# A change to a kernel

A Trainium2 kernel in Tile for eight cores. Each change is traced through the code before it is run; then its result is given, and at the end why.

## The inputs

From the reference program:

~~~python
D_MODEL = 1024
BATCH = 1
SEQ = 2048
DEPTH = 2
CTX_LEN = 256
GRID_W = 64
Q_BLOCK = 128
ROPE_THETA = 10000.0
EPS = 1e-6
A_HEAD_DIM = 128
A_HEADS = D_MODEL // (2 * A_HEAD_DIM)
A_KV_HEADS = A_HEADS // 2
A_WIDTH = A_HEADS * A_HEAD_DIM
A_KV_WIDTH = A_KV_HEADS * A_HEAD_DIM
B_HEAD_DIM = 64
B_HEADS = D_MODEL // (4 * B_HEAD_DIM)
B_QK_WIDTH = B_HEADS * 2 * B_HEAD_DIM
B_WIDTH = B_HEADS * 2 * B_HEAD_DIM
ATTN_WIDTH = A_WIDTH + B_WIDTH
KV_COLS = 2 * A_KV_WIDTH + B_QK_WIDTH + B_WIDTH
ATTN_IN_COLS = KV_COLS + A_WIDTH + B_QK_WIDTH + ATTN_WIDTH
F_GROUPS = 4
F_WIDTH = D_MODEL
F_GROUP_DIM = F_WIDTH // F_GROUPS
N_ATTN_LAYERS = (DEPTH + 1) // 2
N_FOURIER_LAYERS = DEPTH // 2
kernel_name = "hybrid_gqa_diffattn_fourier_dit"
_drawn_inputs = setup_float32
def setup_float32(seed: int = 0) -> dict:
    key = jax.random.key(0)
    ks = jax.random.split(key, 24)
    nrm = lambda k, shape: jax.random.normal(k, shape, dtype=jnp.float32)
    D = D_MODEL
    return {
        "x": nrm(ks[0], (BATCH, SEQ, D)),
        "c": nrm(ks[1], (BATCH, D)),
        "ctx": nrm(ks[2], (BATCH, CTX_LEN, D)),
        "c_ctx": nrm(ks[3], (D,)),
        "ada_w": nrm(ks[4], (DEPTH, D, 3 * D)) * (0.5 * D ** -0.5),
        "ada_b": nrm(ks[5], (DEPTH, 3 * D)) * 0.01,
        "norm_g": 1.0 + 0.02 * nrm(ks[6], (DEPTH, D)),
        "attn_in_w": nrm(ks[7], (N_ATTN_LAYERS, D, ATTN_IN_COLS)) * D ** -0.5,
        "attn_qn_g": 1.0 + 0.02 * nrm(ks[8], (N_ATTN_LAYERS, A_HEAD_DIM)),
        "attn_kn_g": 1.0 + 0.02 * nrm(ks[9], (N_ATTN_LAYERS, A_HEAD_DIM)),
        "lam_q1": 0.1 * nrm(ks[10], (N_ATTN_LAYERS, B_HEAD_DIM)),
        "lam_k1": 0.1 * nrm(ks[11], (N_ATTN_LAYERS, B_HEAD_DIM)),
        "lam_q2": 0.1 * nrm(ks[12], (N_ATTN_LAYERS, B_HEAD_DIM)),
        "lam_k2": 0.1 * nrm(ks[13], (N_ATTN_LAYERS, B_HEAD_DIM)),
        "attn_subln_g": 1.0 + 0.02 * nrm(ks[14], (N_ATTN_LAYERS, 2 * B_HEAD_DIM)),
        "attn_out_w": nrm(ks[15], (N_ATTN_LAYERS, ATTN_WIDTH, D)) * ATTN_WIDTH ** -0.5,
        "fourier_in_w": nrm(ks[16], (N_FOURIER_LAYERS, D, 2 * F_WIDTH)) * D ** -0.5,
        "fourier_out_w": nrm(ks[17], (N_FOURIER_LAYERS, F_WIDTH, D)) * F_WIDTH ** -0.5,
        "final_g": 1.0 + 0.02 * nrm(ks[18], (D,)),
    }
def setup_float32(seed=0):
    import zlib
    import numpy as np
    out = dict(_drawn_inputs(seed))
    spreads = {}
    factors = {'ctx': 4.33,
     'c_ctx': 2.81,
     'ada_b': 6.892,
     'norm_g': 8.0,
     'attn_qn_g': 8.0,
     'attn_kn_g': 8.0,
     'lam_q1': 64.0,
     'lam_k1': 4.906,
     'lam_q2': 64.0,
     'lam_k2': 43.656,
     'attn_subln_g': 31.72,
     'final_g': 8.408}
    for name, (base, spread) in spreads.items():
        noise = np.random.default_rng([zlib.crc32(name.encode()), seed]).standard_normal(out[name].shape)
        drawn = base * np.exp(spread * noise) if base else spread * noise
        out[name] = __import__('jax').numpy.asarray(drawn.astype(out[name].dtype))
    for name, factor in factors.items():
        out[name] = (out[name] * factor).astype(out[name].dtype)
    return out
def setup_inputs():
    return {k: jnp.asarray(v).astype(jnp.bfloat16) for k, v in setup_float32(0).items()}
~~~

## The kernel

This version passes the check below. Parts that the changes do not touch are left out, as marked.

~~~python
import ml_dtypes
import numpy as np
import concourse.bass as bass
import concourse.tile as tile
from concourse import mybir
from concourse.libnrt import get_dma_mask_from_physical, logical_to_physical_core_id
F32 = mybir.dt.float32
BF = mybir.dt.bfloat16
F16 = mybir.dt.float16
AF = mybir.ActivationFunctionType
OP = mybir.AluOpType
AX = mybir.AxisListType
ET = mybir.EngineType
N_CORES = 8
GROUPS = [list(range(8))]
D = 1024
SEQ = 2048
TOK = 256
EPS = 1e-6
ALL = ("core_a", "core_b", "hbm")
def input_shard_spec():
    return {
        "x": (None, ALL, None),
        "ctx": (None, ALL, None),
        "ada_w": (None, None, ALL),
        "ada_b": (None, ALL),
    }
def _rope_tables(dim):
    rows = np.repeat(np.arange(SEQ // 64, dtype=np.float32), 64)
    cols = np.tile(np.arange(64, dtype=np.float32), SEQ // 64)
    quarter = dim // 4
    inv = (10000.0 ** (-np.arange(quarter, dtype=np.float32) / quarter)).astype(np.float32)
    ang = np.stack([rows[:, None] * inv, cols[:, None] * inv], axis=1)
    c, s = np.cos(ang), np.sin(ang)
    C = np.stack([c, c], axis=2).reshape(SEQ, dim)
    S = np.stack([-s, s], axis=2).reshape(SEQ, dim)
    return C.astype(np.float32), S.astype(np.float32)
def _phys(logical):
    return int(logical_to_physical_core_id(logical, node_id_4=0, trn_type="TRN2"))
def _bf(a):
    return np.ascontiguousarray(a).astype(ml_dtypes.bfloat16)
def kernel(tc, ins, outs):
# ... lines 43 to 65 left out
    with contextlib.ExitStack() as es:
        pers = es.enter_context(tc.sbuf_pool(name="pers", bufs=1))
        work = es.enter_context(tc.sbuf_pool(name="work", bufs=2))
        dram = es.enter_context(tc.tile_pool(name="dramp", bufs=1, space=bass.MemoryType.DRAM))
        def T(shape, dt, name, pool=pers):
            return pool.tile(shape, dt, name=name)
# ... lines 72 to 79 left out
        ctx_sb = work.tile([32, D], BF, name="ctx_sb", bufs=1)
        nc.sync.dma_start(out=cvec[:, :, 0], in_=ins["c"][0, :].rearrange("(k p) -> p k", p=128))
        nc.scalar.dma_start(out=cvec[:, :, 1], in_=ins["c_ctx"][:].rearrange("(k p) -> p k", p=128))
        wpool_cm = tc.sbuf_pool(name="wproj", bufs=1)
        wpool = wpool_cm.__enter__()
        ada_w = [None, None]
        def load_ada(l):
            ada_w[l] = wpool.tile([128, 8, 384], BF, name="ada_w", tag="ada_w")
            nc.sync.dma_start(out=ada_w[l][:], in_=ins["ada_w"][l].rearrange("(k p) c -> p k c", p=128))
# ... lines 89 to 106 left out
        def wblock(parts):
            w = wpool.tile([128, 8, 512], BF, name="wblk", tag="wblk", bufs=5)
            o = 0
            for c0, n in parts:
                nc.sync.dma_start(
                    out=w[:, :, o : o + n], in_=w_in[0, :, c0 : c0 + n].rearrange("(k p) c -> p k c", p=128))
                o += n
            return w
        kvpool_cm = tc.sbuf_pool(name="kv", bufs=1, side="right")
        kvpool = kvpool_cm.__enter__()
        kT_all = kvpool.tile([128, 8, 6, 288], F16, name="kT_all")
        v_all = kvpool.tile([128, 8, 2, 6, 130], BF, name="v_all")
        vc_all = kvpool.tile([128, 2, 6, 130], BF, name="vc_all")
        kT_mine = wpool.tile([128, 6, 288], F16, name="kT_mine")
        v_mine = wpool.tile([128, 2, 6, 130], BF, name="v_mine")
        kcT = kvpool.tile([128, 6, 256], F16, name="kcT")
        vc_mine = wpool.tile([32, 6, 130], BF, name="vc_mine")
        vcD = dram.tile([256, 780], BF, name="vcD")
        qT = kvpool.tile([128, 8, 256], F16, name="qT")
# ... lines 126 to 130 left out
        def allgather(dst, src, pattern, stream):
            with tc.collective(replica_groups=GROUPS, shared_outs=[dst], sems=1, stream=stream) as cc:
                (s,) = cc.sems
                inc = cc.remote_dma_broadcast_einops(dst, src, remote_sem=s, repeat=pattern)
                cc.wait_inc(s, inc, acquire=[dst])
            return cc.last_trigger.ins
        def after_send(trigger):
            with tc.issue_after(trigger):
                return nc.gpsimd.memset(mark[:], 0.0).ins
        @contextlib.contextmanager
        def after(ins):
            traced = nc.cur_bb.bb.instructions
            n = len(traced)
            yield
            for i in traced[n:]:
                if "DMA" in type(i).__name__ and not "Remote" in type(i).__name__:
                    tc.add_manual_dep(
                        i, ins.name,
                        mybir.DependencyInfo(mybir.DependencyClass.Sync, mybir.DependencyReason.DATA))
        def alltoall(dst, src, stream):
            with tc.collective(replica_groups=GROUPS, shared_outs=[dst], sems=1, stream=stream) as cc:
                (s,) = cc.sems
                inc = cc.remote_dma_broadcast_einops(dst, src, remote_sem=s, rearrange="R p S f -> S p R f")
                cc.wait_inc(s, inc, acquire=[dst])
        def rstd_of(dst, ssq, p, n, scale):
            nc.gpsimd.tensor_scalar(dst, ssq, scale, EPS, op0=OP.mult, op1=OP.add)
            nc.gpsimd.tensor_tensor(dst, dst, mhalf[:p, :n], op=OP.pow)
        psS_cm = tc.psum_pool(name="psS", bufs=2)
        psS = psS_cm.__enter__()
        psA_cm = tc.psum_pool(name="psA", bufs=2)
        psA = psA_cm.__enter__()
        def big():
            return psA.tile([128, 512], F32, name="big", tag="big", bufs=4)
        def tp(dt=F16):
            return psA.tile([128, 8, 128], dt, name="tp", tag="tp", bufs=2)
# ... lines 166 to 170 left out
        modsD = [dram.tile([2, 3072], F32, name=f"modsD{l}") for l in range(2)]
        mods_mine = [T([2, 384], F32, f"mods_mine{l}") for l in range(2)]
        def ada(l):
            ps = big()
            for k in range(8):
                nc.tensor.matmul(ps[0:2, 0:384], silc[:, k, :], ada_w[l][:, k, :], start=k == 0, stop=k == 7)
            nc.vector.tensor_tensor(mods_mine[l][:], ps[0:2, 0:384], ada_b[:, l], op=OP.add)
            return allgather(modsD[l][:], mods_mine[l][:], "R p f -> S p (R f)", f"ada{l}")
        w_kB = wblock([(512, 512)])
        ada(0)
        hT = wpool.tile([128, 8, 288], F16, name="hT")
        ssx = T([128, 3], F32, "ssx")
        rsx = T([128, 3], F32, "rsx")
        xn = wpool.tile([128, 3, D], F16, name="xn", tag="xn")
        for t in range(3):
            src, p = (x_sb[:, t], 128) if t < 2 else (ctx_sb[:], 32)
            junk = work.tile([128, D], BF, name="junkb", bufs=1)
            nc.scalar.activation(junk[:p], src, AF.Square, accum_out=ssx[:p, t : t + 1])
            rstd_of(rsx[:p, t : t + 1], ssx[:p, t : t + 1], p, 1, 1.0 / D)
            nc.vector.tensor_scalar(xn[:p, t], src, rsx[:p, t : t + 1], None, op0=OP.mult)
        warm = psS.tile([128, 512], F32, name="warm", tag="S")
# ... lines 192 to 199 left out
        cT = psS.tile([128, 8, 32], F16, name="cT", tag="S")
# ... lines 201 to 205 left out
        for tab, gi, sc in ((tabq, 0, 128.0 ** -0.5), (tabk, 1, 1.0)):
# ... lines 207 to 222 left out
        def mod_cols(l, ncol):
            mr = T([32, 128], F32, f"mrows{l}")
            for q in range(2):
                last = nc.sync.dma_start(
                    out=mr[16 * q : 16 * q + 16, :], in_=modsD[l][q, 0:2048].rearrange("(a c) -> a c", c=128))
            ps = psS.tile([128, 512], F32, name="tpm", tag="S")
            nc.tensor.transpose(ps[:, 0:32], mr[:], ident32[0:32, 0:32])
            cols = T([128, 2, 8, 2], F32, f"cols{l}")
            v = ps[:, 0:32].rearrange("p (s a k) -> p a k s", s=2, a=2)
            nc.vector.tensor_copy(cols[:, 0], v[:, 0])
            for q in range(ncol):
                nc.vector.scalar_tensor_tensor(
                    cols[:, 1, :, q], v[:, 1, :, q], 1.0, ngc[:, l, :], op0=OP.add, op1=OP.mult
                )
            return cols, last.ins
# ... lines 238 to 252 left out
        for k in (0, 4, 1, 5, 2, 6, 3, 7):
            src = xT[k // 4].rearrange("p a b -> p (a b)")[:, (k % 4) * 256 : (k % 4 + 1) * 256]
            a, b = cols0[:, 1, k, 0:1], cols0[:, 0, k, 0:1]
            if k < 4:
                nc.vector.tensor_scalar(hT[:, k, 0:256], src, a, b, op0=OP.mult, op1=OP.add)
            else:
                nc.scalar.activation(hT[:, k, 0:256], src, AF.Identity, bias=b, scale=a)
        def proj(w, c0, n, t):
            p = 128 if t < 2 else 32
            ps = big()
            for k in range(8):
                nc.tensor.matmul(
                    ps[:p, 0:n], hT[:, k, t * 128 : t * 128 + p], w[:, k, c0 : c0 + n], start=k == 0, stop=k == 7)
            return ps
        NB = 4
        scr = wpool.tile([128, 3, 4, 128], F32, name="scr", tag="xn")
        def new_r16():
            return wpool.tile([128, 8, 128], F16, name="r16", tag="r16", bufs=5)
        def heads(ps, p, n):
            return ps[:p, 0 : n * 128].rearrange("p (h d) -> p h d", d=128)
        def part_B(r16, ps, p, t, tabB):
            pv = heads(ps, p, NB)
            if tabB is None:
                nc.vector.tensor_copy(r16[:p, :NB], pv)
                return
            t1 = scr[:, 0]
            t2 = scr[:, 1]
            nc.vector.tensor_tensor(
                t1.rearrange("p h (s d) -> p (h s) d", d=64),
                pv.rearrange("p h (s d) -> p (h s) d", d=64),
                tabB[:, t, 0].unsqueeze(1).to_broadcast([128, 2 * NB, 64]),
                op=OP.mult,
            )
            kb = pv.rearrange("p h (s a f q) -> p (h s) a f q", s=2, f=2, q=16)
            ob = t2.rearrange("p h (s a f q) -> p (h s) a f q", s=2, f=2, q=16)
            sb5 = tabB[:, t, 1].rearrange("p (a f q) -> p a f q", f=2, q=16)
            for f in range(2):
                nc.vector.tensor_tensor(
                    ob[:, :, :, f], kb[:, :, :, 1 - f],
                    sb5[:, :, f].unsqueeze(1).to_broadcast([128, 2 * NB, 2, 16]), op=OP.mult)
            nc.vector.tensor_tensor(r16[:, :NB], t1, t2, op=OP.add)
        def part_A(r16, ps, p, nA, t, tabA):
            pv = heads(ps, p, nA)
            kn = wpool.tile([128, 4, 128], F32, name="kn", tag="kn", bufs=2)
            ss = work.tile([128, 4], F32, name="ss")
            rs = work.tile([128, 4], F32, name="rs")
            junk = work.tile([128, 128], F32, name="junk2")
            for h in range(nA):
                nc.scalar.activation(junk[:p], pv[:, h], AF.Square, accum_out=ss[:p, h : h + 1])
            rstd_of(rs[:p, :nA], ss[:p, :nA], p, nA, 1.0 / 128)
            return lambda: part_A2(r16, pv, kn, rs, p, nA, t, tabA)
        def part_A2(r16, pv, kn, rs, p, nA, t, tabA):
            n = NB + nA
            if tabA is None:
                for h in range(nA):
                    nc.vector.scalar_tensor_tensor(
                        r16[:p, NB + h], pv[:, h], rs[:p, h : h + 1], gqk[:p, 1], op0=OP.mult, op1=OP.mult)
                return
            for h in range(nA):
                nc.scalar.activation(kn[:, h], pv[:, h], AF.Copy, scale=rs[:, h : h + 1])
            t1 = scr[:, 2]
            t2 = wpool.tile([128, 4, 128], F32, name="t2a", tag="t2a")
            nc.gpsimd.tensor_tensor(
                t1[:, :nA], kn[:, :nA], tabA[:, t, 0].unsqueeze(1).to_broadcast([128, nA, 128]), op=OP.mult
            )
            k5 = kn[:, :nA].rearrange("p h (a f q) -> p h a f q", f=2, q=32)
            o5 = t2[:, :nA].rearrange("p h (a f q) -> p h a f q", f=2, q=32)
            s5 = tabA[:, t, 1].rearrange("p (a f q) -> p a f q", f=2, q=32)
            for f in range(2):
                nc.gpsimd.tensor_tensor(
                    o5[:, :, :, f], k5[:, :, :, 1 - f],
                    s5[:, :, f].unsqueeze(1).to_broadcast([128, nA, 2, 32]), op=OP.mult)
            nc.gpsimd.tensor_tensor(r16[:, NB:n], t1[:, :nA], t2[:, :nA], op=OP.add)
        def transpose_heads(r16, p, h0, h1, dst):
            ps = tp(F16)
            for h in range(h0, h1):
                nc.tensor.transpose(ps[:, h, :p], r16[:p, h], ident16[:p, :p])
            nc.scalar.copy(dst[:, h0:h1], ps[:, h0:h1, :p])
        with tc.manual_schedule(engines={ET.PE, ET.Activation, ET.DVE}):
            kr = [new_r16() for t in range(3)]
            P3 = (128, 128, 32)
            def k_mm(t):
                part_B(kr[t], proj(w_kB, 0, 512, t), P3[t], t, tabkb if t < 2 else None)
                return part_A(kr[t], proj(w_A, 256, 256, t), P3[t], 2, t, tabk if t < 2 else None)
            def k_T(t, h0, h1):
                transpose_heads(kr[t], P3[t], h0, h1, kT_mine[:, :, t * 128 : t * 128 + P3[t]])
            def v_mm(t):
                dst = v_mine[:, t] if t < 2 else vc_mine[:]
                ps = proj(w_vB, 0, 512, t)
                nc.scalar.copy(dst[:, 0:4, 0:128], heads(ps, P3[t], 4))
                ps = proj(w_A, 0, 256, t)
                nc.vector.tensor_copy(dst[:, 4:6, 0:128], heads(ps, P3[t], 2))
            def mod_ctx():
                for k in range(8):
                    a, b = cols0[:, 1, k, 1:2], cols0[:, 0, k, 1:2]
                    nc.vector.tensor_scalar(hT[:, k, 256:288], cT[:, k], a, b, op0=OP.mult, op1=OP.add)
            def mm8(ps, w, t, k0=0, k1=8):
                for k in range(k0, k1):
                    nc.tensor.matmul(
                        ps[:], hT[:, k, t * 128 : (t + 1) * 128], w[:, k, :], start=k == 0, stop=k == 7)
            qr = [new_r16() for t in range(2)]
            def qB_mm(t):
                ps = psS.tile([128, 512], F32, name="qB", tag="S")
                mm8(ps, w_qB, t)
                part_B(qr[t], ps, 128, t, tabqb)
            rot0 = k_mm(0)
            mod_ctx()
            rot0()
            rot1 = k_mm(1)
            rot1()
            k_T(0, 0, 4)
            rot2 = k_mm(2)
            rot2()
            k_T(1, 0, 4)
            k_T(0, 4, 6)
            qB_mm(0)
            k_T(2, 0, 4)
            k_T(1, 4, 6)
            k_T(2, 4, 6)
            qB_mm(1)
            v_mm(0)
            v_mm(1)
            v_mm(2)
        allgather(kT_all[:].rearrange("p r h t -> p r (h t)"), kT_mine[:].rearrange("p h t -> p (h t)"),
                  "R p f -> S p R f", "k")
        nc.vector.tensor_copy(kcT[:].rearrange("p h (r t) -> p h r t", r=8),
                              kT_all[:, :, :, 256:288].rearrange("p r h t -> p h r t"))
        allgather(v_all[:].rearrange("p r t h d -> p r (t h d)"), v_mine[:].rearrange("p t h d -> p (t h d)"),
                  "R p f -> S p R f", "v")
        allgather(vcD[:], vc_mine[:].rearrange("p h d -> p (h d)"), "R p f -> S (R p) f", "vc")
        ada(1)
        nc.sync.dma_start(out=vc_all[:].rearrange("p t h d -> p t (h d)"),
                          in_=vcD[:].rearrange("(t p) f -> p t f", p=128))
        sublnf = T([128, 128], F32, "sublnf")
        nc.vector.tensor_scalar(sublnf[:], subg[:], 0.5 * (1.0 - 0.2), None, op0=OP.mult)
        gB = [(False, h, (h, h)) for h in range(4)]
        gA = [(True, 4 + j, (4 + 2 * j, 5 + 2 * j)) for j in range(2)]
        groups = [gB[0], gA[0], gB[1], gA[1], gB[2], gB[3]]
        def q_op(g, u, cols):
            isA, kv, qh = g
            if isA:
                return qT[:, qh[u], cols]
            return qT[64 * u : 64 * u + 64, qh[u], cols]
        def k_rows(g, u):
            return slice(0, 128) if g[0] else slice(64 * u, 64 * u + 64)
        mx_of, mrow_of = {}, {}
        def s_chunk(gi, t, ch, between=None):
            g = groups[gi]
            n = 512 if ch < 4 else 256
            if (gi, t) not in mx_of:
                mx_of[gi, t] = work.tile([128, 2, 5], F32, name="mx", bufs=6)
            pss = [psS.tile([128, 512], F32, name="S", tag="S") for u in range(2)]
            for u in range(2):
                r = k_rows(g, u)
                lhs = q_op(g, u, slice(t * 128, (t + 1) * 128))
                if ch < 4:
                    rhs = kT_all[r, 2 * ch : 2 * ch + 2, g[1], 0:256]
                else:
                    rhs = kcT[r, g[1], :]
                nc.tensor.matmul(pss[u][:, :n], lhs, rhs, start=True, stop=True)
            for u in range(2):
                nc.vector.tensor_reduce(mx_of[gi, t][:, u, ch : ch + 1], pss[u][:, :n], axis=AX.X, op=OP.max)
                if between:
                    between()
        mm_of = {}
        def m_max(gi, t):
            mm_of[gi, t] = work.tile([128, 2], BF, name="mm", bufs=4)
            nc.vector.tensor_reduce(mm_of[gi, t][:], mx_of[gi, t][:], axis=AX.X, op=OP.max)
        def m_rows(gi, t):
            ps = psS.tile([128, 2, 128], F32, name="mps", tag="S")
            for u in range(2):
                nc.tensor.matmul(
                    ps[:, u], mm_of[gi, t][:, u : u + 1].to_broadcast([128, 128]), identb[:], start=True, stop=True)
            if gi not in mrow_of:
                mrow_of[gi] = work.tile([128, 512], BF, name="mrow")
            nc.vector.tensor_scalar(
                mrow_of[gi][:].rearrange("p (u t c) -> p u t c", u=2, t=2)[:, :, t], ps[:], -1.0, None, op0=OP.mult)
        chunks = [(g, t, ch) for g in range(6) for t in range(2) for ch in range(5)]
        with tc.manual_schedule(engines={ET.PE, ET.Activation, ET.DVE}):
            qps = [None, None]
            gps = [None, None]
            qa2 = [None, None]
            def q_A(t, k0, k1):
                if k0 == 0:
                    qps[t] = big()
                mm8(qps[t], w_qA, t, k0, k1)
                if k1 == 8:
                    qa2[t] = part_A(qr[t], qps[t], 128, 4, t, tabq)
            def q_T(t, h0):
                transpose_heads(qr[t], 128, h0, h0 + 4, qT[:, :, t * 128 : (t + 1) * 128])
            def gate(t, half, k0, k1):
                cs = slice(512 * half, 512 * half + 512)
                if k0 == 0:
                    gps[t] = big()
                ps = gps[t]
                mm8(ps, w_g[half], t, k0, k1)
                if k1 == 8:
                    th = work.tile([128, 512], F32, name="junk")
                    nc.scalar.activation(th[:], ps[:], AF.Tanh, scale=0.5)
                    nc.scalar.copy(gs[:, t, cs], ps[:])
                    nc.gpsimd.tensor_tensor(th[:], th[:], gs[:, t, cs], op=OP.mult)
                    nc.gpsimd.tensor_tensor(gs[:, t, cs], gs[:, t, cs], th[:], op=OP.add)
                if half == 1 and k1 == 8:
                    gB_ = gs[:, t, 512:1024].rearrange("p (h d) -> p h d", d=128)
                    nc.gpsimd.tensor_tensor(
                        gB_, gB_, sublnf[:].unsqueeze(1).to_broadcast([128, 4, 128]), op=OP.mult)
            q_T(0, 0)
            fill = [lambda k=k: q_A(0, k, k + 2) for k in (0, 2, 4, 6)]
            fill += [lambda k=k: q_A(1, k, k + 2) for k in (0, 2, 4, 6)]
            fill[4] = lambda: (q_T(1, 0), q_A(1, 0, 2))
            fill[5] = lambda: (qa2[0](), q_A(1, 2, 4))
            for t in range(2):
                fill += [lambda t=t, h=h, k=k: gate(t, h, k, k + 2) for h in range(2) for k in (0, 2, 4, 6)]
            fill.insert(13, lambda: qa2[1]())
            fill.insert(19, lambda: q_T(0, 4))
            fill.insert(26, lambda: q_T(1, 4))
            def between():
                if fill:
                    fill.pop(0)()
            for c in chunks[:14]:
                s_chunk(*c, between=between)
                if c[0] == 0 and c[2] == 4:
                    m_max(0, c[1])
                    m_rows(0, c[1])
            while fill:
                between()
            cols1, _ = mod_cols(1, 1)
        lam2 = T([128, 2], F32, "lam2")
        lamj = T([128, 64], F32, "lamj")
        neglam = T([128, 1], F32, "neglam")
        for i in range(2):
            nc.vector.tensor_tensor_reduce(
                lamj[:], lamv[:, 2 * i], lamv[:, 2 * i + 1], 1.0, 0.0, OP.mult, OP.add, lam2[:, i : i + 1]
            )
        nc.scalar.activation(lam2[:], lam2[:], AF.Exp)
        nc.vector.scalar_tensor_tensor(neglam[:], lam2[:, 1:2], -0.2, lam2[:, 0:1], op0=OP.add, op1=OP.subtract)
        psA_cm.__exit__(None, None, None)
        wpool_cm.__exit__(None, None, None)
        w2_cm = tc.sbuf_pool(name="w2", bufs=1, reuse_waits="tile")
        w2 = w2_cm.__enter__()
        psB_cm = tc.psum_pool(name="psB", bufs=1, reuse_waits="tile")
        psB = psB_cm.__enter__()
        def k_tile(g, u, pr, i):
            r = k_rows(g, u)
            if pr < 8:
                return kT_all[r, pr, g[1], i * 128 : (i + 1) * 128]
            return kcT[r, g[1], i * 128 : (i + 1) * 128]
        def v_tile(g, pr, i):
            if pr < 8:
                return v_all[:, pr, i, g[1], 0:129]
            return vc_all[:, i, g[1], 0:129]
        st_of = {}
        def sel_round(gi, pr):
            g = groups[gi]
            mr = mrow_of[gi]
            ps = [psB.tile([128, 512], F32, name=f"ST{b}", tag=f"ST{b}", bufs=2) for b in range(2)]
            st_of[gi, pr] = ps
            for b in range(2):
                r = slice(64 * b, 64 * b + 64)
                rhs = mr[r, :] if g[0] else mr[r, b * 256 : (b + 1) * 256].unsqueeze(1).to_broadcast([64, 2, 256])
                nc.tensor.matmul(ps[b][:], selB[r], rhs, start=True, stop=False)
        def st_round(gi, pr):
            g = groups[gi]
            ps = st_of.pop((gi, pr))
            if g[0]:
                for i in range(2):
                    nc.tensor.matmul(
                        ps[i][:], k_tile(g, 0, pr, i), qT[:, g[2][0] : g[2][0] + 2, :].rearrange("p h t -> p (h t)"),
                        start=False, stop=True)
            else:
                for i in range(2):
                    for u in range(2):
                        nc.tensor.matmul(
                            ps[u][:, i * 256 : (i + 1) * 256], k_tile(g, u, pr, i), q_op(g, u, slice(0, 256)),
                            start=False, stop=i == 1)
            pt = [work.tile([128, 512], BF, name=f"PT{b}", bufs=4) for b in range(2)]
            for b in range(2):
                nc.scalar.activation(pt[b][:], ps[b][:], AF.Exp)
            return pt
        def pv_round(gi, pr, pt, U):
            g = groups[gi]
            for a in range(2):
                for b in range(2):
                    i, u = (a, b) if g[0] else (b, a)
                    for t in range(2):
                        nc.tensor.matmul(
                            U[u][:, t * 129 : (t + 1) * 129],
                            pt[a][:, b * 256 + t * 128 : b * 256 + (t + 1) * 128],
                            v_tile(g, pr, i),
                            start=pr == 0 and i == 0 and t == 0,
                            stop=pr == 8 and i == 1 and t == 1,
                        )
        def fold_gate(eng, w, l, k):
            return eng.tensor_tensor(w[:, k], w[:, k], gbc[:, l], op=OP.mult).ins
        def og_transpose(t, k0, k1, ps=None):
            if ps is None:
                ps = psS.tile([128, 8, 128], BF, name="ogp", tag="S")
            for k in range(k0, k1):
                nc.tensor.transpose(ps[:, k], og[:, t, k * 128 : (k + 1) * 128], identb[:])
            dst, src = ogT[:, k0:k1, t * 128 : (t + 1) * 128], ps[:, k0:k1]
            if t == 0:
                nc.vector.tensor_copy(dst, src)
            else:
                nc.scalar.copy(dst, src)
        def post_last(gi, U):
            c = 512 + groups[gi][1] * 128
            uv = [U[u][:, 0:258].rearrange("p (t c) -> p t c", t=2) for u in range(2)]
            rl = [work.tile([128, 2], F32, name=f"rl{u}") for u in range(2)]
            o = work.tile([128, 2, 128], F32, name="ob")
            sq = work.tile([128, 2, 128], F32, name="obsq")
            vs = work.tile([128, 2], F32, name="obv")
            for u in range(2):
                nc.vector.reciprocal(rl[u][:], uv[u][:, :, 128])
            for t in range(2):
                nc.scalar.activation(o[:, t], uv[0][:, t, 0:128], AF.Copy, scale=rl[0][:, t : t + 1])
            nc.vector.tensor_scalar(rl[1][:], rl[1][:], neglam[:, 0:1], None, op0=OP.mult)
            for t in range(2):
                nc.vector.scalar_tensor_tensor(
                    o[:, t], uv[1][:, t, 0:128], rl[1][:, t : t + 1], o[:, t], op0=OP.mult, op1=OP.add)
                nc.scalar.activation(
                    sq[:, t], o[:, t], AF.Square, scale=128.0 ** -0.5, accum_out=vs[:, t : t + 1])
            nc.vector.tensor_scalar(vs[:], vs[:], EPS, None, op0=OP.add)
            nc.gpsimd.tensor_tensor(vs[:], vs[:], mhalf[:, 0:2], op=OP.pow)
            for t in range(2):
                nc.vector.scalar_tensor_tensor(
                    og[:, t, c : c + 128], o[:, t], vs[:, t : t + 1], gs[:, t, c : c + 128], op0=OP.mult, op1=OP.mult)
        def post(gi, U):
            g = groups[gi]
            us = work.tile([128, 2, 258], F32, name="us")
            nc.scalar.copy(us[:, 0], U[0][:, 0:258])
            nc.vector.tensor_copy(us[:, 1], U[1][:, 0:258])
            uv = us[:].rearrange("p u (t c) -> p u t c", t=2)
            rl = work.tile([128, 2, 2], F32, name="rl")
            nc.vector.reciprocal(rl[:], uv[:, :, :, 128])
            if g[0]:
                nc.gpsimd.tensor_scalar(rl[:], rl[:], 0.5, None, op0=OP.mult)
                for u in range(2):
                    c = (g[2][u] - 4) * 128
                    for t in range(2):
                        uo = uv[:, u, t, 0:128]
                        nc.gpsimd.tensor_scalar(uo, uo, rl[:, u, t : t + 1], None, op0=OP.mult)
                        nc.gpsimd.tensor_tensor(og[:, t, c : c + 128], uo, gs[:, t, c : c + 128], op=OP.mult)
            else:
                c = 512 + g[1] * 128
                nc.gpsimd.tensor_scalar(rl[:, 1], rl[:, 1], neglam[:, 0:1], None, op0=OP.mult)
                o = work.tile([128, 2, 128], F32, name="ob")
                sq = work.tile([128, 2, 128], F32, name="obsq")
                vs = work.tile([128, 2], F32, name="obv")
                for t in range(2):
                    nc.gpsimd.tensor_scalar(o[:, t], uv[:, 0, t, 0:128], rl[:, 0, t : t + 1], None, op0=OP.mult)
                    nc.gpsimd.tensor_scalar(
                        uv[:, 1, t, 0:128], uv[:, 1, t, 0:128], rl[:, 1, t : t + 1], None, op0=OP.mult)
                    nc.gpsimd.tensor_tensor(o[:, t], o[:, t], uv[:, 1, t, 0:128], op=OP.add)
                def rest():
                    for t in range(2):
                        nc.scalar.activation(sq[:, t], o[:, t], AF.Square, accum_out=vs[:, t : t + 1])
                    rstd_of(vs[:], vs[:], 128, 2, 1.0 / 128)
                    for t in range(2):
                        nc.gpsimd.tensor_scalar(o[:, t], o[:, t], vs[:, t : t + 1], None, op0=OP.mult)
                        nc.gpsimd.tensor_tensor(og[:, t, c : c + 128], o[:, t], gs[:, t, c : c + 128], op=OP.mult)
                later.append(rest)
        later = []
        rowq = []
        rounds = [(g, pr) for g in range(6) for pr in range(9)]
        todo = list(chunks[14:])
        pts, U_of = {}, {}
        with tc.manual_schedule(engines={ET.PE, ET.Activation, ET.DVE, ET.Pool}):
            def s_next():
                c = todo.pop(0)
                s_chunk(*c)
                if c[2] == 4:
                    m_max(c[0], c[1])
                    rowq.append(c[:2])
            def pv(i):
                gi, pr = rounds[i]
                if pr == 0:
                    U_of[gi] = [psB.tile([128, 512], F32, name=f"U{u}", tag=f"U{u}") for u in range(2)]
                pv_round(gi, pr, pts.pop(i), U_of[gi])
                if i == 0:
                    with after(nc.cur_bb.bb.instructions[-1]):
                        load_second()
                if 14 <= i < 46 and i % 4 == 2:
                    fold_gate(nc.gpsimd, wo, 0, (i - 14) // 4)
                if pr == 4 and later:
                    later.pop()()
                if gi == 5 and pr in (6, 7):
                    og_transpose(pr - 6, 0, 7)
                if pr == 8:
                    (post if gi < 4 else post_last)(gi, U_of[gi])
            wo = w2.tile([128, 8, D], BF, name="wo", tag="wo")
            wfi = w2.tile([128, 8, 2 * D], BF, name="wfi", tag="wfi")
            gbc = w2.tile([128, 2, D], F32, name="gbc")
            tabn = w2.tile([128, 4, 4, 2, 512], BF, name="tabn")
            dgt = w2.tile([128, 2, 512], BF, name="dgt")
            def load_second():
                nc.sync.dma_start(out=wo[:], in_=w_out[0].rearrange("(k p) c -> p k c", p=128))
                for l in range(2):
                    nc.sync.dma_start(out=gbc[:, l], in_=modsD[l][0, 2048:3072].partition_broadcast(128))
                nc.sync.dma_start(out=wfi[:], in_=wf_in[0].rearrange("(k p) c -> p k c", p=128))
                nc.sync.dma_start(out=dgt[:], in_=dftg_t[:].rearrange("(k p) c -> p k c", p=128))
                nc.sync.dma_start(out=tabn[:], in_=dftn_t[:].rearrange("(i p) r a k -> p i r a k", p=128))
            for b in range(28):
                i = 2 * b
                want = min(len(todo), max(0, int(2.3 * (b + 1)) - (46 - len(todo)))) if b < 27 else 0
                if want > 1:
                    s_next()
                    want -= 1
                if b < 27:
                    for j in (i, i + 1):
                        sel_round(*rounds[j])
                    for j in (i, i + 1):
                        pts[j] = st_round(*rounds[j])
                crosses = 0 < b and rounds[i - 1][1] == 0
                if crosses:
                    pv(i - 2)
                for _ in range(want):
                    s_next()
                if 0 < b:
                    if not crosses:
                        pv(i - 2)
                    pv(i - 1)
                while rowq:
                    m_rows(*rowq.pop(0))
        psB_cm.__exit__(None, None, None)
        psS_cm.__exit__(None, None, None)
        kvpool_cm.__exit__(None, None, None)
        l1_cm = tc.sbuf_pool(name="l1", bufs=1, reuse_waits="tile", side="right")
        l1 = l1_cm.__enter__()
        def L(shape, dt, name, tag=None):
            return l1.tile(shape, dt, name=name, tag=tag or name)
        psT_cm = tc.psum_pool(name="psT", bufs=1, reuse_waits="tile")
        psT = psT_cm.__enter__()
        psC_cm = tc.psum_pool(name="psC", bufs=1, reuse_waits="tile")
        psC = psC_cm.__enter__()
        def cbig():
            return psC.tile([128, 512], F32, name="cbig", tag="cbig", bufs=6)
        def ctp():
            return psT.tile([128, 8, 128], BF, name="ctp", tag="ctp", bufs=2)
        def pair():
            return [cbig(), cbig()]
        def mean_square(ps, ss, rs):
            for c in range(2):
                junk = work.tile([128, 512], F32, name="junk")
                nc.scalar.activation(
                    junk[:], ps[c][:], AF.Square, scale=D ** -0.5, accum_out=ss[:, c : c + 1])
            nc.vector.scalar_tensor_tensor(rs, ss[:, 0:1], EPS, ss[:, 1:2], op0=OP.add, op1=OP.add)
            return nc.gpsimd.tensor_tensor(rs, rs, mhalf[:, 0:1], op=OP.pow).ins
        x1h = L([128, 2, D], BF, "x1h")
        ss1 = L([128, 2, 3], F32, "ss1")
        xn1 = L([128, 2, D], BF, "xn1")
        h1T = [L([128, 8, 128], BF, f"h1T{t}") for t in range(2)]
        uT = [L([128, 8, 128], BF, f"uT{t}") for t in range(2)]
        abs_ = [L([128, 8, 256], BF, f"abs{t}") for t in range(2)]
        abr = [L([128, 8, 256], BF, f"abr{t}") for t in range(2)]
        gT = L([128, 8, TOK], BF, "gT")
        powered = []
        def norm(t, ps):
            powered.append(mean_square(ps, ss1[:, t, 0:2], ss1[:, t, 2:3]))
            rs = ss1[:, t, 2:3]
            nc.vector.tensor_scalar(xn1[:, t, 0:512], ps[0][:], rs, None, op0=OP.mult)
            nc.scalar.activation(xn1[:, t, 512:1024], ps[1][:], AF.Copy, scale=rs)
        def mod(t):
            pt = [ctp(), ctp()]
            for k in range(8):
                nc.tensor.transpose(pt[k // 4][:, k % 4], xn1[:, t, k * 128 : (k + 1) * 128], identb[:])
            for k in (0, 4, 1, 5, 2, 6, 3, 7):
                a, b = cols1[:, 1, k, 0:1], cols1[:, 0, k, 0:1]
                dst, src = h1T[t][:, k], pt[k // 4][:, k % 4]
                if k < 4:
                    nc.vector.tensor_scalar(dst, src, a, b, op0=OP.mult, op1=OP.add)
                else:
                    nc.scalar.activation(dst, src, AF.Identity, bias=b, scale=a)
        def keep_x1(t):
            nc.scalar.copy(x1h[:, t, 0:512], cb[t][0][:])
            nc.vector.tensor_copy(x1h[:, t, 512:1024], cb[t][1][:])
        def u_mm(t):
            ps = pair()
            for ct in range(8):
                for k in range(8):
                    nc.tensor.matmul(
                        ps[ct // 4][:, (ct % 4) * 128 : (ct % 4 + 1) * 128], wfi[:, k, ct * 128 : (ct + 1) * 128], h1T[t][:, k],
                        start=k == 0, stop=k == 7)
            return ps
        def u_out(t, ps):
            nc.scalar.copy(uT[t][:, 0:4].rearrange("p c t -> p (c t)"), ps[0][:])
            nc.vector.tensor_copy(uT[t][:, 4:8].rearrange("p c t -> p (c t)"), ps[1][:])
        def dft_g(t):
            for gp in range(2):
                ps = pair()
                for q in range(2):
                    g = gp * 2 + q
                    for k in range(2):
                        nc.tensor.matmul(
                            ps[q][:], uT[t][:, 2 * g + k], dgt[:, k, :],
                            start=k == 0, stop=k == 1)
                for q in range(2):
                    g = gp * 2 + q
                    src = ps[q][:].rearrange("p (a s c) -> p a s c", a=2, s=2)
                    dst = abs_[t][:, 2 * g : 2 * g + 2].rearrange("p s (a c) -> p a s c", a=2)
                    if q == 0:
                        nc.vector.tensor_copy(dst, src)
                    else:
                        nc.scalar.copy(dst, src)
            alltoall(abr[t][:], abs_[t][:], f"ab{t}")
        def g_proj(q):
            ps = cbig()
            for cc_ in range(2):
                ct = q * 2 + cc_
                for t in range(2):
                    for k in range(8):
                        nc.tensor.matmul(
                            ps[:, cc_ * 256 + t * 128 : cc_ * 256 + (t + 1) * 128],
                            wfi[:, k, D + ct * 128 : D + (ct + 1) * 128], h1T[t][:, k],
                            start=k == 0, stop=k == 7)
            th = work.tile([128, 512], F32, name="junk")
            nc.scalar.activation(th[:], ps[:], AF.Tanh, scale=0.5)
            nc.vector.scalar_tensor_tensor(
                gT[:, q * 2 : q * 2 + 2, :].rearrange("p c t -> p (c t)"), th[:], 1.0, ps[:],
                op0=OP.add, op1=OP.mult)
        def radix4(t, eng):
            X = abr[t][:].rearrange("p (m i) (a c) -> p m i a c", m=4, a=2)
            e_, o_, d_, f_ = (L([128, 2, 2, 128], BF, f"{nm}{t}", tag=f"{nm}_") for nm in "eodf")
            z = zr[t]
            eng.tensor_tensor(d_[:], X[:, 0], X[:, 2], op=OP.subtract)
            eng.tensor_tensor(f_[:], X[:, 1], X[:, 3], op=OP.subtract)
            nc.vector.tensor_tensor(e_[:], X[:, 0], X[:, 2], op=OP.add)
            nc.vector.tensor_tensor(o_[:], X[:, 1], X[:, 3], op=OP.add)
            nc.vector.tensor_tensor(z[:, 0], e_[:], o_[:], op=OP.add)
            nc.vector.tensor_tensor(z[:, 2], e_[:], o_[:], op=OP.subtract)
            nc.vector.tensor_tensor(z[:, 1, :, 0], d_[:, :, 0], f_[:, :, 1], op=OP.subtract)
            nc.vector.tensor_tensor(z[:, 1, :, 1], d_[:, :, 1], f_[:, :, 0], op=OP.add)
            nc.vector.tensor_tensor(z[:, 3, :, 0], d_[:, :, 0], f_[:, :, 1], op=OP.add)
            nc.vector.tensor_tensor(z[:, 3, :, 1], d_[:, :, 1], f_[:, :, 0], op=OP.subtract)
        fs = [L([128, 8, 32, 4], BF, f"fs{t}") for t in range(2)]
        fg = [L([128, 8, 128], BF, f"fg{t}") for t in range(2)]
        ns = {}
        def dft_n(t, tt):
            if t not in ns:
                ns[t] = pair()
            ps = ns[t]
            for r in (0, 2, 1, 3):
                for i in range(2):
                    for a in range(2):
                        nc.tensor.matmul(
                            ps[r // 2][:, (r % 2) * 256 : (r % 2 + 1) * 256], zr[tt][:, r, i, a],
                            tabn[:, 2 * i + tt, r, a, t * 256 : (t + 1) * 256],
                            start=tt == 0 and r % 2 == 0 and i == 0 and a == 0,
                            stop=tt == 1 and r % 2 == 1 and i == 1 and a == 1)
        def dft_out(t):
            for r in (0, 2):
                dst = fs[t][:].rearrange("p d j r -> p r (d j)")[:, r : r + 2]
                src = ns[t][r // 2][:].rearrange("p (r c) -> p r c", r=2)
                if r == 0:
                    nc.scalar.mul(dst, src, 0.5 / SEQ ** 0.5)
                else:
                    nc.vector.tensor_scalar(dst, src, 0.5 / SEQ ** 0.5, None, op0=OP.mult)
            alltoall(fr[t][:], fs[t][:].rearrange("p d j r -> p d (j r)"), f"f{t}")
        def gate_f(t, h):
            ks = slice(4 * h, 4 * h + 4)
            nc.vector.tensor_tensor(fg[t][:, ks], fr[t][:, ks], gT[:, ks, t * 128 : (t + 1) * 128], op=OP.mult)
        with tc.manual_schedule(engines={ET.PE, ET.Activation, ET.DVE}):
            cb = [pair() for t in range(2)]
            def cb_mm(t, c, k0, k1):
                cs = slice(c * 512, (c + 1) * 512)
                if k0 == 0:
                    nc.tensor.matmul(cb[t][c][:], identb[:], x_sb[:, t, cs], start=True, stop=False)
                for k in range(k0, k1):
                    nc.tensor.matmul(
                        cb[t][c][:], ogT[:, k, t * 128 : (t + 1) * 128], wo[:, k, cs], start=False, stop=k == 7)
# ... lines 822 to 829 left out
            wfo = w2.tile([128, 8, D], BF, name="wfo", tag="wo")
# ... lines 831 to 835 left out
            for k in range(4):
                f = fold_gate(nc.gpsimd, wfo, 1, k)
                tc.add_manual_dep(f, powered[1].name, mybir.DependencyInfo(
# ... lines 839 to 870 left out
        oE = w2.tile([128, 2, 2, 8, 512], BF, name="oE", tag="wfi")
        ov = out[0].rearrange("(r t p) (c d) -> t c p r d", t=2, p=128, c=2)
        with tc.collective(replica_groups=GROUPS, shared_outs=[oE[:]], sems=4, stream="o") as cc:
# ... lines 874 to 894 left out
            for t in range(2):
                for c in range(2):
                    cs = slice(c * 512, (c + 1) * 512)
                    for arm in tc.SwitchCoreId(engines=[ET.Pool, ET.SP], n=128):
# ... lines 899 to 901 left out
                        if me != 0:
                            cc.remote_dma(
                                oE[:, t, c, me], o16[:, t, cs], remote_sem=sem, pid=root % 8,
                                routing_id=arm.pa.rid,
                                dma_engine_mask=get_dma_mask_from_physical(_phys(arm.logical), root))
                        else:
                            if t == 0 and c == 0:
                                cc.wait_entry_barrier(synchronizes=[oE[:]])
                            inc = sum(
# ... lines 911 to 920 left out
~~~

## The check

Each version is built for the chip and then run in the instruction-level simulator with its race detector on. The run must end, and the outputs must be finite and agree with the reference within bounds. A version can fail by a data race, a semaphore race, a deadlock, NaN or inf, wrong values, a read of memory that it has not written, or a refusal by the build. The simulator fills memory that was never written with NaN and refuses most reads of bytes that still belong to an earlier tile. Tile gives a tile its slot at its first write; tiles of one tag take their slots in the order in which the code first writes them, while other ready work may be reordered; a deadlock over slots is found when the kernel is built.

## Change 1, to the kernel above

~~~diff
--- before.py
+++ after.py
@@ -427,6 +427,7 @@
                 mrow_of[gi] = work.tile([128, 512], BF, name="mrow")
             nc.vector.tensor_scalar(
                 mrow_of[gi][:].rearrange("p (u t c) -> p u t c", u=2, t=2)[:, :, t], ps[:], -1.0, None, op0=OP.mult)
+        LEAD = 18
         chunks = [(g, t, ch) for g in range(6) for t in range(2) for ch in range(5)]
         with tc.manual_schedule(engines={ET.PE, ET.Activation, ET.DVE}):
             qps = [None, None]
@@ -469,11 +470,11 @@
             def between():
                 if fill:
                     fill.pop(0)()
-            for c in chunks[:14]:
+            for c in chunks[:LEAD]:
                 s_chunk(*c, between=between)
-                if c[0] == 0 and c[2] == 4:
-                    m_max(0, c[1])
-                    m_rows(0, c[1])
+                if c[2] == 4:
+                    m_max(c[0], c[1])
+                    m_rows(c[0], c[1])
             while fill:
                 between()
             cols1, _ = mod_cols(1, 1)
@@ -614,7 +615,7 @@
         later = []
         rowq = []
         rounds = [(g, pr) for g in range(6) for pr in range(9)]
-        todo = list(chunks[14:])
+        todo = list(chunks[LEAD:])
         pts, U_of = {}, {}
         with tc.manual_schedule(engines={ET.PE, ET.Activation, ET.DVE, ET.Pool}):
             def s_next():
@@ -653,19 +654,17 @@
                 nc.sync.dma_start(out=tabn[:], in_=dftn_t[:].rearrange("(i p) r a k -> p i r a k", p=128))
             for b in range(28):
                 i = 2 * b
-                want = min(len(todo), max(0, int(2.3 * (b + 1)) - (46 - len(todo)))) if b < 27 else 0
-                if want > 1:
+                if todo:
                     s_next()
-                    want -= 1
+                crosses = 0 < b and rounds[i - 1][1] == 0
+                if crosses:
+                    pv(i - 2)
                 if b < 27:
                     for j in (i, i + 1):
                         sel_round(*rounds[j])
                     for j in (i, i + 1):
                         pts[j] = st_round(*rounds[j])
-                crosses = 0 < b and rounds[i - 1][1] == 0
-                if crosses:
-                    pv(i - 2)
-                for _ in range(want):
+                if todo:
                     s_next()
                 if 0 < b:
                     if not crosses:
~~~

### Trace

1. The hunks in order.
 - `LEAD = 18` is a Python constant; it touches no memory.
 - The lead loop runs `chunks[:LEAD]` instead of `chunks[:14]`, and `m_max`/`m_rows` run at every `c[2] == 4`, not only for group 0. Tags: `S` (psS, 2 slots), `mx` (6), `mm` (4), `mrow` (no bufs argument, pool `work`, 2 slots).
 - `todo` starts at chunk 18.
 - In the round loop `want` is gone. One `s_next()` precedes the rounds, one follows the `st_round` calls, and the `crosses` `pv(i - 2)` moves ahead of `sel_round`. Tags: `S`, `mx`, `mm`, `mrow`, `ST0/ST1`, `U0/U1`, `PT0/PT1`.

2. Lead loop, operands. Does a chunk of group 1 read `qT` before it is written? `fill` holds 4+4+16+3 = 27 entries, and each `s_chunk` pops two after its own matmuls. Chunk 10 is the first of (1, t=0) and reads `qT[:, 4..5, 0:128]`. Ten chunks have popped 20 entries, numbers 0 to 19, and number 19 is `q_T(0, 4)`. Chunk 15 is the first of (1, t=1); entry 26, `q_T(1, 4)`, is popped within chunk 13. Both halves are therefore written earlier in the code, which closes this question. Chunks 14 to 17 call `between` on an empty list, which `if fill` covers.

3. Lead loop, statistics. `m_max` runs at chunks 4, 9 and 14: (0,0), (0,1) and (1,0). `m_rows(0,0)` creates the first `mrow` tile, `m_rows(0,1)` fills its second half, and `m_rows(1,0)` creates the second `mrow` tile. Both slots are now taken. `mx` tiles begun: (0,0), (0,1), (1,0), (1,1), four of six. In the old code the chunk 14 statistics came from `s_next` through `rowq`; now the lead does it, once, so nothing is lost or doubled.

4. Supply of chunks to the rounds. After trip b, 18 + 2(b+1) chunks are done. `sel_round(gi, 0)` needs `mrow_of[gi]` with both halves, that is, chunk 10·gi + 9.
 - Group 1: chunk 19 in trip 0; needed by round 9, trip 4.
 - Group 2: chunk 29 in trip 5; needed by round 18, trip 9.
 - Group 3: chunk 39 in trip 10; needed by round 27, trip 13.
 - Group 4: chunk 49 in trip 15; needed by round 36, trip 18.
 - Group 5: chunk 59 in trip 20; needed by round 45, trip 22.
 No row is late. The 42 remaining chunks end in trip 20, and `if todo` covers the rest.

5. The moved `pv`. `crosses` holds where i − 1 is a multiple of 9: i = 10, 28, 46, so b = 5, 14, 23. At b = 5, `pv(8)` pops `pts[8]`, which trip 4 stored. Round 8 is pr 8 of group 0, so `post(0, ...)` is then issued; `pv(9)` afterwards creates the group 1 `U` pair. The order of pv calls is unchanged. At b = 23, `pv(44)` and `post(4→post_last)` come before the sels of rounds 46 and 47, which were not dependent on it. This closes.

6. Are rows produced too early? The `mrow` tag has 2 slots, so the tile of group 2 takes the slot of group 0. The slot is free only after the last accessor of `mrow_of[0]`, which is `sel_round(0, 8)`: `rhs = ... mr[r, b * 256 : ...]`. Round 8 is i = 8, thus trip 4.
 The group 2 tile is first written by `m_rows(2, 0)`, queued when chunk 24 = (2, 0, 4) is done. Trips 0 to 2 take chunks 18 to 23. The first `s_next` of trip 3 takes chunk 24, and `rowq` gets (2, 0). The `while rowq` at the end of trip 3 issues `m_rows(2, 0)`. The write therefore precedes, in code order, two reads of the tile whose slot it needs.

7. Comparison with the old pace. There, cumulative chunks after trip b were 14 + int(2.3(b+1)). Trip 3 gives 14 + 9 = 23, and trip 4 gives 14 + 11 = 25, so chunk 24 fell in trip 4 and its `m_rows` ran at the end of that trip, after the sels of rounds 8 and 9. The passing code thus has its last read before the write; the new pace moves the write one trip earlier.

8. Can the early write simply wait? The block is `tc.manual_schedule(engines={ET.PE, ET.Activation, ET.DVE, ET.Pool})`, so each of these engines keeps code order. DVE, at the end of trip 3, reaches `nc.vector.tensor_scalar(mrow_of[gi]...)` and waits for PE to finish `sel_round(0, 8)`. PE at that point has issued the two matmuls of `m_rows` into `mps`, a tile of tag `S`. Next in PE order, trip 4 begins with `s_next()` for chunk 26, before the sels.
 `s_chunk` creates two `S` tiles: `pss = [psS.tile(... tag="S") for u in range(2)]`. The tag has two slots, and one holds `mps`, whose only reader is the blocked DVE `tensor_scalar`. The other slot held an `S` tile of chunk 25, whose `tensor_reduce` stands earlier in DVE order, so that slot frees. One of the two matmuls can go; the other needs the slot of `mps`.

9. The cycle in full: DVE `tensor_scalar` for (2,0) waits for the `mrow` slot, which waits for PE `sel_round(0, 8)`; that stands behind the second score matmul of chunk 26 in PE order; that matmul waits for the `S` slot of `mps`; that slot waits for the same DVE `tensor_scalar`. Could another order of PE escape? The `if todo: s_next()` stands above the sels, and PE is in the manual set, so no. Could `mrow` have more slots? `work` is `bufs=2` and the `mrow` call passes none. The cycle is closed on every schedule.

10. Remaining places. Group 3's tile, at chunk 34 (trip 8), would want the slot of group 1, whose last reader is round 17, also trip 8, with its sel before the `rowq` drain; that one is in order. Group 4's tile at chunk 44 (trip 13) follows round 26, trip 13; in order. Group 5's at chunk 54 (trip 18) follows round 35, trip 17; in order. Only group 2 is early. `mm` has at most two unread tiles, below its four.

11. Forecast: operand order, row supply and the moved `pv` hold. The group 2 `mrow` write in trip 3 is one trip ahead of the last read of group 0's rows, and the two `S` slots turn that wait into a cycle between PE and DVE. The fault is certain and concerns slots, so the build should report a deadlock before any value is computed.

Verdict before the run: it deadlocks (chance of passing: 4 in 100).

### Result

The version deadlocked.

~~~text
concourse.bass_interp.DeadlockException: Deadlock detected!
Tile mrow_1098 (needed by I-1099, InstTensorScalarPtr from kernel.py::428) is waiting for a slot of tag 'mrow' (without tag= or offset=, a tile's tag is its name) of pool 'work' (bufs=2); all of that tag's slots are held by mrow_684, mrow_833.
Tile S_1101 (needed by I-1103, InstMatmult from kernel.py::412) is waiting for a slot of tag 'S' (without tag= or offset=, a tile's tag is its name) of pool 'psS' (bufs=2); all of that tag's slots are held by S_1100, mps_1095.
Tile oE_2984 (needed by I-2986, InstRemoteDMABroadcastHostgenTriggerAnt from kernel.py::872) is waiting for a slot of tag 'wfi' of pool 'w2' (bufs=1); all of that tag's slots are held by wfi_881.
Tile wfo_2478 (needed by I-2479, InstDMACopy from kernel.py::830) is waiting for a slot of tag 'wo' of pool 'w2' (bufs=1); all of that tag's slots are held by wo_880.
If the tiles on a line above must be live at the same time, raise bufs= for their tag or give some of them another tag.
Core 0, ins I-1104, InstTensorReduce from kernel.py::414 deadlocked waiting for instruction I-1099, InstTensorScalarPtr from kernel.py::428 to start in instruction I-1104
Core 0, ins I-1105, InstTensorReduce from kernel.py::414 deadlocked waiting for instruction I-1103, InstMatmult from kernel.py::412 to complete in instruction I-1105
Core 0, ins I-1105, InstTensorReduce from kernel.py::414 deadlocked waiting for instruction I-1104, InstTensorReduce from kernel.py::414 to start in instruction I-1105
Core 0, ins I-1108, InstMatmult from kernel.py::514 deadlocked waiting for instruction I-1103, InstMatmult from kernel.py::412 to start in instruction I-1108
Core 0, ins I-1109, InstMatmult from kernel.py::514 deadlocked waiting for instruction I-1108, InstMatmult from kernel.py::514 to start in instruction I-1109
Core 0, ins I-1112, InstMatmult from kernel.py::514 deadlocked waiting for instruction I-1109, InstMatmult from kernel.py::514 to start in instruction I-1112
[cut]
~~~

## Trying a fix

Steps 6 to 9 found it: mrow_1098, first written by I-1099, lacks a slot, and I-1103 needs S_1101 while mps_1095 holds one. The drain must keep a group's rows back until every sel_round of the group two before is issued; a third mrow slot would cost SBUF.

~~~diff
--- before.py
+++ after.py
@@ -671,5 +671,5 @@
                         pv(i - 2)
                     pv(i - 1)
-                while rowq:
+                while rowq and 9 * (rowq[0][0] - 1) <= i + 2:
                     m_rows(*rowq.pop(0))
         psB_cm.__exit__(None, None, None)
~~~

Rounds below i + 2 have their sels issued at the drain, so (2,0) waits from trip 3 to trip 4 (9 <= 10); groups 3, 4 and 5 pass at trips 8, 13 and 18 (18 <= 18, 27 <= 28, 36 <= 38). No row reaches its first sel late, mm holds few tiles, and no memory is added. The remaining risk is a second wait hidden behind the first, perhaps around the moved pv or the left-out lines. Chance of passing: 91 in 100.

The patched version passed the check.

The run confirms that the gated drain, with `LEAD = 18` and two chunks a trip kept, removes the deadlock, and the check finds no second fault; the patched version was not run on a chip. The patch cures the fault. It gives up only the early `m_rows(2, 0)`, now at the end of trip 4. The lead loop calls `m_rows` without the gate, so with a `LEAD` of 25 or more it would have to leave the rows of group 2 to the gated `rowq`.

## Why change 1 failed

Tag `mrow` has two slots (`work` is `bufs=2`), and `tc.manual_schedule(...)` keeps PE and DVE in code order. A write that reuses a slot must therefore stand after the old tile's last read, or PE must be able to reach that read without anything that the waiting write holds back.

In the passing kernel the pace protected these lines: 23 chunks after trip 3 and 25 after trip 4 put `m_rows(2, 0)` after round 8's select.

On a chip. The build stops while the instructions are being ordered, so no program exists and nothing reaches a chip.

The trace in hindsight. The deciding steps 6, 8 and 9 hold: 26 chunks are done after trip 3, so chunk 24 falls in it, while round 8 lies in trip 4. Step 10's count that only group 2 is early also stands, with chunks 34, 44 and 54 in trips 8, 13 and 18, against last readers in trips 8, 13 and 17. The patched version agrees: its gate moves only group 2's first rows. None of these steps rested on a left-out line.

To carry over. When a change speeds up the producer of a rotating tag within a manually ordered block, recount the trip of each tile's first write against the last read of the tile whose slot it takes. Include any other tag, here `S`, that a queue must acquire before reaching that read.
